# A change to a kernel

A Trainium2 kernel in raw Bass. Each change is traced through the code before it is run; then its result is given, and at the end why.

## The inputs

From the reference program:

~~~python
D_MODEL = 1024
BATCH = 1
SEQ = 512
DEPTH = 1
N_META = 16
BLOCK = 128
N_PAD = BLOCK - N_META
EPS = 1e-6
N_BRANCH = 4
SB_DIM = 64
SB_HEADS = D_MODEL // 128
SB_W = SB_HEADS * SB_DIM
RET_QK = 64
RET_V = 128
RET_HEADS = D_MODEL // 256
RET_QK_W = RET_HEADS * RET_QK
RET_V_W = RET_HEADS * RET_V
RW_DIM = 64
RW_HEADS = D_MODEL // 128
RW_W = RW_HEADS * RW_DIM
RW_W_LORA = 64
RW_A_LORA = 64
RW_V_LORA = 32
RW_G_LORA = 128
RW_IN = 3 * RW_W + RW_W_LORA + RW_A_LORA + RW_G_LORA
RW_LN_EPS = 64e-5
SW_DIM = 64
SW_QH = D_MODEL // 128
SW_KVH = SW_QH // 4
SW_G = SW_QH // SW_KVH
SW_Q_W = SW_QH * SW_DIM
SW_KV_W = SW_KVH * SW_DIM
WINDOW = 128
D_FF = 4 * D_MODEL
IN_SIZES = (SB_W, SB_W, SB_W,
            RET_QK_W, RET_QK_W, RET_V_W, RET_V_W,
            RW_IN,
            SW_Q_W, SW_KV_W, SW_KV_W,
            N_BRANCH * D_MODEL)
N_IN = 3 * SB_W + 2 * RET_QK_W + 2 * RET_V_W + RW_IN + SW_Q_W + 2 * SW_KV_W + N_BRANCH * D_MODEL
def setup_inputs(seed: int = 0) -> dict:
    key = jax.random.key(seed)
    keys = list(jax.random.split(key, 40))
    f32 = jnp.float32
    D = D_MODEL
    def nrm(shape, scale):
        return jax.random.normal(keys.pop(), shape, f32) * scale
    def gain(shape):
        return 1.0 + nrm(shape, 0.05)
    return {
        'x': nrm((BATCH, SEQ, D), 1.0),
        'meta': nrm((N_META, D), 1.0),
        'norm1_g': gain((DEPTH, D)),
        'w_in': nrm((DEPTH, D, N_IN), D ** -0.5),
        'rw_mu': jax.random.uniform(keys.pop(), (DEPTH, RW_IN), f32),
        'rw_w0': jax.random.uniform(keys.pop(), (DEPTH, RW_W), f32, -6.0, -1.0),
        'rw_w2': nrm((DEPTH, RW_W_LORA, RW_W), 0.5 * RW_W_LORA ** -0.5),
        'rw_a0': nrm((DEPTH, RW_W), 0.5),
        'rw_a2': nrm((DEPTH, RW_A_LORA, RW_W), 0.5 * RW_A_LORA ** -0.5),
        'rw_g2': nrm((DEPTH, RW_G_LORA, RW_W), RW_G_LORA ** -0.5),
        'rw_kk': 1.0 + nrm((DEPTH, RW_W), 0.1),
        'rw_ka': 1.0 + nrm((DEPTH, RW_W), 0.1),
        'rw_rk': nrm((DEPTH, RW_HEADS, RW_DIM), 0.1),
        'rw_ln_g': gain((DEPTH, RW_W)),
        'rw_ln_b': nrm((DEPTH, RW_W), 0.02),
        'rw_v0': nrm((DEPTH - 1, RW_W), 0.5),
        'rw_v1': nrm((DEPTH - 1, D, RW_V_LORA), D ** -0.5),
        'rw_v2': nrm((DEPTH - 1, RW_V_LORA, RW_W), 0.5 * RW_V_LORA ** -0.5),
        'sw_qn_g': gain((DEPTH, SW_DIM)),
        'sw_kn_g': gain((DEPTH, SW_DIM)),
        'sw_sink': nrm((DEPTH, SW_QH), 0.5),
        'p_sb': nrm((DEPTH, SB_W, D), SB_W ** -0.5),
        'p_ret': nrm((DEPTH, RET_V_W, D), RET_V_W ** -0.5),
        'p_rw': nrm((DEPTH, RW_W, D), RW_W ** -0.5),
        'p_sw': nrm((DEPTH, SW_Q_W, D), SW_Q_W ** -0.5),
        'w_o': nrm((DEPTH, D, D), D ** -0.5),
        'norm2_g': gain((DEPTH, D)),
        'w_up': nrm((DEPTH, D, D_FF), D ** -0.5),
        'w_down': nrm((DEPTH, D_FF, D), 0.5 * D_FF ** -0.5),
    }
def setup_inputs(seed=0):
    import zlib
    import numpy as np
    out = dict(_drawn_inputs(seed))
    spreads = {}
    factors = {'rw_w2': 8.0,
     'rw_kk': 2.827,
     'rw_ln_g': 4.39,
     'rw_ln_b': 8.0,
     'sw_qn_g': 8.0,
     'sw_kn_g': 8.0,
     'sw_sink': 8.0,
     'norm2_g': 2.855}
    for name, (base, spread) in spreads.items():
        noise = np.random.default_rng([zlib.crc32(name.encode()), seed]).standard_normal(out[name].shape)
        drawn = base * np.exp(spread * noise) if base else spread * noise
        out[name] = __import__('jax').numpy.asarray(drawn.astype(out[name].dtype))
    for name, factor in factors.items():
        out[name] = (out[name] * factor).astype(out[name].dtype)
    return out
~~~

## The kernel

This version passes the check below. Parts that the changes do not touch are left out, as marked.

~~~python
from contextlib import ExitStack
import numpy as np
import concourse.bass as bass
from concourse import mybir
ALU = mybir.AluOpType
ACT = mybir.ActivationFunctionType
AX = mybir.AxisListType
F32 = mybir.dt.float32
F32R = mybir.dt.float32r
P = 128
D = 1024
KD = D // P
T = 512
NB = T // P
N_META = 16
MB = 32
L = MB + T
# ... lines 18 to 21 left out
HD = 64
# ... lines 23 to 26 left out
CH = 64
NCHUNK = 1 + T // CH
LEVELS = 6
NEG = -1.0e30
# ... lines 31 to 40 stand in the diff
RET_POST_FILL = [(0, 1), (1, 2), (1, 2), (2, 2)]
SW_FILL = [(2, 2)] * 2 + [(2, 1)] * 4 + [(1, 1)] * 2
SW_END_FILL = 2
RAW_SLOTS = 3
W_SLOTS = 4
UW = KD * P
def proj_jobs(br):
    return [("proj", br, i) for i in range(KD)]
def gate_jobs(br):
    return [("gate", br, i) for i in range(KD)]
def av_jobs(name):
# ... lines 52 to 62 stand in the diff
PHASE_E = proj_jobs(BRANCH_RET) + gate_jobs(BRANCH_SW)
PHASE_O = [("wo", c, b) for c in range(4) for b in range(NB)]
FH = DFF // P // 2
# ... lines 66 to 69 left out
JOBS = (PHASE_C + PHASE_A + PHASE_B + PHASE_D + PHASE_E + proj_jobs(BRANCH_SW) + PHASE_O + up_jobs(0) +
        down_jobs(0) + up_jobs(1) + down_jobs(1))
JOB_NO = {j: n for n, j in enumerate(JOBS)}
def units_of(job):
# ... lines 74 to 85 stand in the diff
        return [("p", a, b // 2)]
    if kind == "wo":
        return [("w_o", 2 * a), ("w_o", 2 * a + 1)]
    if kind == "up":
        return [("w_up", a * FH + b)]
    c, kk = b
    return [("w_down", a * FH // 2 + kk, c)]
UNITS, UNIT_NO, LAST_JOB = [], {}, {}
for _n, _j in enumerate(JOBS):
    for _u in units_of(_j):
        if _u not in UNIT_NO:
            UNIT_NO[_u] = len(UNITS)
            UNITS.append(_u)
        LAST_JOB[UNIT_NO[_u]] = _n
NU = len(UNITS)
KIND_NO, _c = [], {}
# ... lines 102 to 112 stand in the diff
    for n, u in enumerate(UNITS):
        if u[0] == "p":
            m = ps[u[1]][0][:, 256 * u[2]:256 * u[2] + 256]
        elif u[0] == "w_down":
            m = w_down[0][256 * u[1]:256 * u[1] + 256, 512 * u[2]:512 * u[2] + 512]
        else:
            m = {"w_in": w_in, "w_o": w_o, "w_up": w_up}[u[0]][0][:, P * u[1]:P * u[1] + P]
# ... lines 120 to 167 left out
def build(nc, x, meta, weights, lora, consts, params, gain, out):
    with ExitStack() as ctx:
# ... lines 170 to 189 left out
        h_hi = place("h_hi", [P, KD, L], F32R)
        x_lo = place("x_lo", [P, KD, T], F32R, at=[cursor[0]])
        h_lo = place("h_lo", [P, KD, L], F32R)
        raw = place("raw", [P, RAW_SLOTS, UW])
        w_hi = place("w_hi", [P, W_SLOTS, UW], F32R)
        w_lo = place("w_lo", [P, W_SLOTS, UW], F32R)
# ... lines 196 to 276 left out
        rvm = place("ret_vm", [MB, T], at=at)
# ... lines 278 to 288 left out
        rv = place("ret_v", [P, NB, T], at=at)
# ... lines 290 to 295 left out
        dvmd = place("sw_vmd", [P, 2, 4, HD], at=at)
# ... lines 297 to 299 left out
        dq = place("sw_q", [P, 4, T], at=at)
        dk = place("sw_k", [P, L], at=at)
        dv = place("sw_v", [P, NB, P], at=at)
        assert at[0] <= ret_in_at
        dk2 = place("sw_k2", [P, 2, L], at=[ret_in_at])
        table_at = SBUF_BASE + 4 * CONST_AT["rw_mask"][0]
        assert [k for k in CONSTS][3:6] == ["rw_mask", "levels", "scan_keep"] and \
            CONST_AT["suffix"][0] - CONST_AT["rw_mask"][0] >= 2 * L
        dsq = place("sw_sq", [P, 2, L], at=[table_at])
        assert at[0] <= top
# ... lines 310 to 316 left out
        h2n = place("h2n", [P, NB, D], at=at)
        pst = ctx.enter_context(nc.psum_tensor("pst", [P, 8, 512], F32))
# ... lines 319 to 328 stand in the diff
        swap_in = [sem(f"swap_in{i}") for i in range(2)]
        xb_in = [sem(f"xb_in{b}") for b in range(NB)]
# ... lines 331 to 334 left out
        dense_done = sem("dense_done")
# ... lines 336 to 368 left out
        spill_out = [sem("spill_out0"), sem("spill_out1")]
        gates_in, ret_qk_in, sw_in = sem("gates_in"), sem("ret_qk_in"), sem("sw_in")
        ret_g_in, ret_v_in = sem("ret_g_in"), sem("ret_v_in")
# ... lines 372 to 417 left out
        def h_parts(b):
            if b == NB:
                return [(pst[:, 1, 0:KD * MB].rearrange("p (k c) -> p k c", k=KD), (slice(0, KD), slice(0, MB)), 3)]
            cols, n = slice(MB + P * b, MB + P * b + P), [1, 4, 6, 8][b]
            return [(pst[:, h_bank(b, i), :].rearrange("p (k c) -> p k c", k=4), (slice(4 * i, 4 * i + 4), cols), n + i)
                    for i in range(2)]
        def job_slot(n):
            return n % 2
# ... lines 426 to 588 left out
        def _(pool):
# ... lines 590 to 592 left out
            def low(upto_unit):
                while done[0] < min(upto_unit, NU):
                    u = done[0]
                    pool.wait_ge(hi_ready, u + 1)
                    nc.gpsimd.tensor_tensor(w_lo[:, u % W_SLOTS, :], raw[:, u % RAW_SLOTS, :],
                                            w_hi[:, u % W_SLOTS, :].bitcast(F32), ALU.subtract).then_inc(lo_ready, 1)
                    done[0] += 1
# ... lines 600 to 603 left out
            def sb_values():
                pool.wait_ge(pool_step, 1)
                pool.wait_ge(*emptied(JOB_NO[("av", 1, 0)]))
# ... lines 607 to 609 left out
            def keep_later(v, blocks):
                return nc.gpsimd.affine_select(out=v, in_=v, compare_op=ALU.is_gt, fill=0.0, base=0,
# ... lines 612 to 623 left out
            def sw_values():
                pool.wait_ge(yl_ready, 12)
                pool.wait_ge(zeros_ready, 4)
                nc.gpsimd.memset(dvmd[:], 0.0).then_inc(pool_step, 1)
# ... lines 628 to 634 stand in the diff
                nc.gpsimd.memset(rsz[:], 0.0).then_inc(zeros_ready, 1)
            piece = [FIRST_PIECE[len(PHASE_C)]]
            def pieces(k):
# ... lines 638 to 644 stand in the diff
                pieces(FIRST_PIECE.get(n + k, len(PIECES)) - FIRST_PIECE[n])
            low(UNIT_NO[units_of(PHASE_C[-1])[0]] + W_SLOTS)
            pool.wait_ge(rw_elem, 4)
            pool.wait_ge(table_in, 32)
            pieces(sum(RW_PREP_FILL))
# ... lines 650 to 660 left out
                        ALU.mult).then_inc(m_ready[g], 1)
            for b in range(NB + 1):
# ... lines 663 to 669 stand in the diff
                    pieces(fill["c1"][l] + fill["tu"][l])
                pieces(fill["f"] + fill["wz"] + fill["mn"] + fill["end"])
            pieces(sum(RW_NORM_FILL))
# ... lines 673 to 675 left out
            low(NU)
        @block.scalar
        def _(act):
# ... lines 679 to 684 left out
            def high(upto_unit):
                while units[0] < min(upto_unit, NU):
                    u = units[0]
                    act.wait_ge(raw_in[u % RAW_SLOTS], 16 * (u // RAW_SLOTS + 1))
                    if u >= W_SLOTS:
                        act.wait_ge(dense_done, LAST_JOB[u - W_SLOTS] + 1)
                    nc.scalar.activation(w_hi[:, u % W_SLOTS, :], raw[:, u % RAW_SLOTS, :], ACT.Copy)\
# ... lines 692 to 698 stand in the diff
            def token_scale(b):
                r, src = (P, xt[:, b, :]) if b < NB else (MB, xm[:])
# ... lines 701 to 704 left out
            def token_high(b):
                for src, dst, n in h_parts(b):
                    act.wait_ge(ht_done, n + 1)
                    A(h_hi[:, dst[0], dst[1]], src, ACT.Copy).then_inc(hhi_ready, 1)
# ... lines 709 to 711 left out
            high(1)
# ... lines 713 to 717 left out
            high(2)
            token_high(2)
            token_high(3)
            high(RAW_SLOTS)
            nc.scalar.preload_act_table_set("exp_and_others")
            act.wait_ge(par_ready, 4)
            def c_copy(i):
                n = JOB_NO[PHASE_C[i]]
                act.wait_ge(dense_done, n + 1)
                if i >= 3:
                    act.wait_ge(c_mixed, i - 2)
                A(halves(cbuf[:, i % 3, 1:L + 1]), pair(job_slot(n)), ACT.Copy).then_inc(c_copied, 1)
                after_job(n)
            def rw_prep(t):
# ... lines 732 to 748 left out
                if t == 3:
                    pieces(RW_PREP_FILL[0])
# ... lines 751 to 756 left out
            def pieces(k):
                for _ in range(k):
                    n, part, parts = PIECES[piece[0]]
                    if part == parts - 1:
                        job(n)
                    piece[0] += 1
            def jobs(k):
                n = PIECES[piece[0]][0]
                pieces(FIRST_PIECE.get(n + k, len(PIECES)) - FIRST_PIECE[n])
            def spill_job(n):
                kind, a, b = JOBS[n]
                i, s = SPILL_NO[n], job_slot(n)
                one, buf = pst[:, 2 * s, :], stage[:, i % 2, :]
                if i >= 2:
                    act.wait_ge(spill_out[i % 2], 16 * (i // 2))
                func, scale, rows, to = ACT.Copy, 1.0, P, spill[kind]
                if kind == "bk" or kind == "dk":
                    src, n_ = pair(s), L
                    buf_in = halves(buf)
                    dst = to[:, a, :] if kind == "bk" else to
                else:
# ... lines 778 to 790 stand in the diff
                A(buf_in, src, func, scale=scale).then_inc(spill_copied, 1)
                after_job(n)
                act.wait_ge(spill_copied, i + 1)
                act.dma_start(dst, buf[0:rows, 0:n_]).then_inc(spill_out[i % 2], 16)
# ... lines 795 to 801 stand in the diff
                swap_halves(1)
            def reload_late():
# ... lines 804 to 814 stand in the diff
                one, two = pst[:, 2 * s, :], pair(s)
                if kind in ("aq", "ak", "gate", "up") + SPILLED:
                    act.wait_ge(dense_done, n + 1)
                if kind in SPILLED:
                    spill_job(n)
                    return
                if kind == "aq":
                    A(sb_q[:, a, :], one, ACT.Copy, scale=float(HD) ** -0.5).then_inc(job_out[kind], 1)
                elif kind == "ak":
                    A(halves(sb_k[:, a, :]), two, ACT.Copy).then_inc(job_out[kind], 1)
                elif kind == "gate":
# ... lines 826 to 834 left out
                elif kind == "up":
# ... lines 836 to 840 left out
                    if a == 1 and b == 0:
                        act.wait_ge(dense_done, n)
# ... lines 843 to 857 left out
            def swap_halves(t):
                for to, at_ in ((slice(0, HD), slice(HD, P)), (slice(HD, P), slice(0, HD))):
                    act.dma_start(sb_kx[t % 2][to, :].rearrange("p (a b) -> p a b", a=2),
                                  sb_k[at_, t, MB:].rearrange("p (a b) -> p a b", a=2)[:, :, P:2 * P]).then_inc(swap_in[t % 2], 16)
                    act.dma_start(sb_qx[to, t % 2, :], sb_q[at_, t, P:T]).then_inc(swap_in[t % 2], 16)
# ... lines 863 to 892 left out
            def sb_end(grp):
                for t in (2 * grp, 2 * grp + 1):
                    act.wait_ge(o_done, t + 1)
                    if t == 0:
                        assert PIECES[piece[0]][0] >= y_free(BRANCH_SB)
                        act.wait_ge(dense_done, y_free(BRANCH_SB))
# ... lines 899 to 914 left out
            def ret_norm(h):
# ... lines 916 to 919 left out
                if h == 0:
                    assert PIECES[piece[0]][0] >= y_free(BRANCH_RET)
                    act.wait_ge(dense_done, y_free(BRANCH_RET))
                A(y_hi[:, h, :], ro[:, h, :], ACT.Copy).then_inc(yh_ready, 1)
            def sw_square(i):
                n, src = (T, dq[:, i - 1, :]) if i else (L, dk[:])
                if i == 0:
                    act.wait_ge(sw_in, 48)
# ... lines 928 to 939 left out
            def sw_keys():
                act.wait_ge(dn_ready, 1)
                act.wait_ge(ro_done, NB)
                for kv in range(2):
                    own, other = slice(HD * kv, HD * kv + HD), slice(HD - HD * kv, P - HD * kv)
                    act.dma_start(dk2[other, kv, :], dk[own, :]).then_inc(dk2_in, 16)
# ... lines 946 to 960 left out
            def sw_out(i):
                b, kv = i // 2, i % 2
                act.wait_ge(do_done, i + 1)
                o = pst[:, 6, P:3 * P].rearrange("p (t q) -> p t q", t=2)
                if i < YSW_STEPS:
                    A(ysw[:, 2 * kv:2 * kv + 2, P * b:P * b + P], o, ACT.Copy).then_inc(ysw_ready, 1)
                    return
                if i == YSW_STEPS:
                    assert PIECES[piece[0]][0] >= y_free(BRANCH_SW)
                    act.wait_ge(dense_done, y_free(BRANCH_SW))
                A(y_hi[:, 2 * kv:2 * kv + 2, P * b:P * b + P], o, ACT.Copy).then_inc(yh_ready, 1)
# ... lines 972 to 979 left out
            def merge_tile(k):
                if k == 0:
                    act.wait_ge(dense_done, JOB_NO[("gate", BRANCH_SW, KD - 1)] + 1)
                act.wait_ge(job_out["proj"], 3 * KD + k + 1)
                A(x_hi[:, k, :], merged[:, k, :], ACT.Copy, scale=0.5).then_inc(m_hi, 1)
            def norm2(b):
                if b == 0:
                    act.wait_ge(m_lo, KD)
# ... lines 988 to 991 left out
            def norm2_turn(b):
                for k in range(KD):
# ... lines 994 to 1007 left out
            pieces(RW_PREP_FILL[1])
            for b, (n, c0) in enumerate(rw_blocks):
                m = chunks_of(b)[0][2]
                act.wait_ge(tok_done, 4 * b + 1)
                A(FK[0:n, :, 0, :], pst[0:n, 4, :].rearrange("p (h d) -> p h d", h=RWH), ACT.Copy).then_inc(tok_act, 1)
# ... lines 1013 to 1019 stand in the diff
                        for to, at_, hs, bank in by_parity(b, g):
                            last = A(C1[to, hs, 0:m], two(pst[at_, bank, 0:128])[:, :, 0:m], ACT.Copy)
                        last.then_inc(c1_copied[g], 1)
                    pieces(fill["c1"][l] + fill["tu"][l])
                act.wait_ge(f_done, 2 * b + 1)
                for to, at_, hs, bank in by_parity(b, 0):
                    last = A(FK[to, hs, 1, :], two(pst[at_, bank, 0:128]), ACT.Copy)
                last.then_inc(f_copied[0], 1)
                act.wait_ge(wz_done, 2 * b + 2)
                for to, at_, hs, bank in by_parity(b, 1):
                    last = A(FK[to, hs, :, :], pst[at_, bank, 256:512].rearrange("p (h a d) -> p h a d", h=2, a=2),
                             ACT.Copy)
                last.then_inc(wz_ready[1], 1)
                pieces(fill["f"] + fill["wz"] + fill["mn"] + fill["end"])
                if b == 0:
                    continue
                for ci, (_, col, _) in enumerate(chunks_of(b)):
# ... lines 1037 to 1063 left out
        def _(dve):
# ... lines 1065 to 1141 left out
            def pieces(k):
                for _ in range(k):
                    n, part, parts = PIECES[piece[0]]
                    if part == parts - 1:
                        job(n)
                    piece[0] += 1
# ... lines 1148 to 1150 left out
            def job(n):
# ... lines 1152 to 1154 left out
                if kind in ("av", "proj", "wo"):
                    dve.wait_ge(dense_done, n + 1)
                if kind == "av":
                    cols = slice(2 * P * a, 2 * P * a + 2 * P)
                    if b == 0:
                        dve.wait_ge(yl_ready, 4)
                        V.tensor_copy(sb_vm[:, cols], pst[0:MB, 2 * s, 0:2 * P]).then_inc(job_out[kind], 1)
                    else:
                        V.tensor_copy(sb_v[:, b - 1, cols], pst[:, 2 * s, 0:2 * P]).then_inc(job_out[kind], 1)
# ... lines 1164 to 1175 left out
                elif kind == "wo":
                    dve.wait_ge(x2_in, 16)
                    dst = x2[:, b, 2 * P * a:2 * P * a + 2 * P]
                    V.tensor_tensor(dst, pst[:, 2 * s, 0:2 * P], dst, ALU.add).then_inc(job_out[kind], 1)
# ... lines 1180 to 1186 left out
                elif kind == "down":
                    c, kk = b
                    if kk == FH // 2 - 1:
                        dve.wait_ge(dense_done, n + 1)
                        for blk in range(NB):
                            dst = x2[:, blk, T * c:T * c + T]
                            V.tensor_tensor(dst, pst[:, down_bank(c, blk), :], dst, ALU.add)\
                                .then_inc(job_out["down"], 1)
            def sb_keys():
                dve.wait_ge(zeros_ready, 3)
                dve.wait_ge(*all_out("ak", ("ak", 3, 0)))
# ... lines 1198 to 1229 left out
            def sb_end(grp):
                for t in (2 * grp, 2 * grp + 1):
                    dve.wait_ge(yh_ready, y_count(BRANCH_SB) + t + 1)
# ... lines 1233 to 1239 stand in the diff
                                    C("ret_qdec", P * t, P * t + P).unsqueeze(1).broadcast_to([P, NB, P]),
                                    ALU.mult).then_inc(rqd_ready, 1)
                dve.wait_ge(tanh_done, 3)
                V.scalar_tensor_tensor(out=rg[:], in0=rth[:], scalar=1.0, in1=rg[:], op0=ALU.add, op1=ALU.mult)
            def ret_scores(b):
                n = P if b else MB
                dve.wait_ge(rkt_done, b + 1)
                V.tensor_tensor(rkd[0:n], pst[0:n, 4, 0:2 * P].rearrange("p (h d) -> p h d", h=RETH),
                                C("ret_kdec" if b else "ret_kdec_meta", rows=n).unsqueeze(2).broadcast_to([n, RETH, HD]),
# ... lines 1249 to 1255 left out
            def ret_out(b):
                if b < NB:
# ... lines 1258 to 1262 left out
                    for h in range(RETH):
                        r = slice(HD * (h % 2), HD * (h % 2) + HD)
# ... lines 1265 to 1282 left out
            def sw_keys():
                dve.wait_ge(dn_ready, 1)
                dve.wait_ge(ro_done, NB)
                for kv in range(2):
                    own = slice(HD * kv, HD * kv + HD)
                    V.tensor_copy(dk2[own, kv, :], dk[own, :]).then_inc(keys_copied, 1)
            def sw_scores(i):
                b, kv = i // 2, i % 2
# ... lines 1291 to 1326 left out
            def sw_out(i):
                b, kv = i // 2, i % 2
                if i < YSW_STEPS:
                    return
                ts, cols = slice(2 * kv, 2 * kv + 2), slice(P * b, P * b + P)
# ... lines 1332 to 1346 left out
            def norm2_low(b):
                for k in range(KD):
                    if k % 4 == 0:
                        dve.wait_ge(h2hi_ready, KD * b + k + 4)
# ... lines 1351 to 1434 left out
            for t in range(4):
# ... lines 1436 to 1444 left out
                dve.wait_ge(post_done, 3 * t + 3)
                V.tensor_tensor(y, y, pst[:, 6, :], ALU.mult).then_inc(yf_ready, 1)
# ... lines 1447 to 1453 stand in the diff
                ret_scores=ret_scores, ret_out=ret_out, ret_norm=ret_norm, sw_norm=sw_norm, sw_keys=sw_keys,
                sw_scores=sw_scores, sw_probs=sw_probs, sw_turn=sw_turn, sw_out=sw_out,
                merge_tile=merge_tile, norm2=norm2, norm2_low=norm2_low))
        @block.tensor
        def _(pe):
            M = nc.tensor.matmul
            def wslice(tile, u, k):
                return tile[:, u % W_SLOTS, P * k:P * k + P]
            def product3(out, terms, first=True, final=True):
                for i, ((lh, ll), (rh, rl)) in enumerate(terms):
                    M(out, lh, rh, start=(first and i == 0), stop=False)
                    M(out, lh, rl, start=False, stop=False)
                    last = M(out, ll, rh, start=False, stop=(final and i == len(terms) - 1))
                return last
            def up_product(s, u, k, toks):
                return product3(pst[:, 2 * s, toks], [((wslice(w_hi, u, k), wslice(w_lo, u, k)),
                                                       (x_hi[:, k, toks], x_lo[:, k, toks]))], k == 0, k == KD - 1)
            def job_begin(n, emptied_before=True):
                s = job_slot(n)
                if n >= 2 and emptied_before:
                    pe.wait_ge(*emptied(n - 2))
                pe.wait_ge(lo_ready, UNIT_NO[units_of(JOBS[n])[-1]] + 1)
                return s
            def feature_job(job, cols, part=0, parts=1):
                n = JOB_NO[job]
# ... lines 1479 to 1487 stand in the diff
                        last = product3(pst[:, 2 * s + i, 0:c1 - c0],
                                        [((wslice(w_hi, u, k), wslice(w_lo, u, k)),
                                          (h_hi[:, k, c0:c1], h_lo[:, k, c0:c1]))], k == 0, k == KD - 1)
                if part == parts - 1:
                    last.then_inc(dense_done, 1)
# ... lines 1493 to 1498 left out
            def token_turn(b):
                pe.wait_ge(hn_ready, TOKEN_ORDER.index(b) + 1)
                for k in range(KD):
# ... lines 1502 to 1507 left out
                    if k == KD - 1 or k == 3 and b < NB:
# ... lines 1509 to 1546 left out
            def pieces(k):
                for _ in range(k):
                    n, part, parts = PIECES[piece[0]]
                    job(n, part, parts)
                    piece[0] += 1
            def jobs(k):
                n = PIECES[piece[0]][0]
                pieces(FIRST_PIECE.get(n + k, len(PIECES)) - FIRST_PIECE[n])
            def job(n, part, parts):
                kind, a, b = JOBS[n]
                u = UNIT_NO[units_of(JOBS[n])[0]]
                if kind in ("aq", "bq", "bg", "dq", "gate", "rgate"):
# ... lines 1559 to 1576 stand in the diff
                    us = u % W_SLOTS
                    ws = [slice(2 * P * k + P * (b % 2), 2 * P * k + P * (b % 2) + P) for k in range(4)]
                    product3(pst[:, 2 * s, :], [((w_hi[:, us, ws[k]], w_lo[:, us, ws[k]]), (y_hi[:, k, :], y_lo[:, k, :]))
                                                for k in range(4)]).then_inc(dense_done, 1)
                elif kind == "wo":
                    s = job_begin(n)
                    us = u % W_SLOTS
                    toks = slice(P * b, P * b + P)
                    for k in range(KD):
                        if a == b == 0:
                            pe.wait_ge(m_lo, k + 1)
                        last = product3(pst[:, 2 * s, 0:2 * P].rearrange("p (a f) -> p a f", a=2),
                                        [((x_hi[:, k, toks], x_lo[:, k, toks]),
                                          (w_hi[:, us:us + 2, P * k:P * k + P], w_lo[:, us:us + 2, P * k:P * k + P]))],
                                        k == 0, k == KD - 1)
                    last.then_inc(dense_done, 1)
                elif kind == "up":
                    if a == 1 and b < 2:
                        pe.wait_ge(job_out["down"], 4)
                        s = job_begin(n, emptied_before=False)
                    elif a == 0 and b < 2:
                        s = job_slot(n)
                    else:
                        s = job_begin(n)
                    toks = slice(T // 2 if a == 0 and b < 2 else 0, T)
                    for k in range(KD):
                        if a == b == 0:
                            pe.wait_ge(h2lo_ready, KD * (NB - 1) + k + 1)
                        last = up_product(s, u, k, toks)
                    last.then_inc(dense_done, 1)
                elif kind == "down":
# ... lines 1608 to 1612 left out
                    us = u % W_SLOTS
                    for j in range(2):
                        f = 2 * kk + j
                        ws = slice(T * j, T * j + T)
                        for blk in range(NB):
# ... lines 1618 to 1620 left out
                            toks = slice(P * blk, P * blk + P)
# ... lines 1622 to 1624 left out
                    last.then_inc(dense_done, 1)
# ... lines 1626 to 1696 left out
            def sb_o(h):
# ... lines 1698 to 1703 left out
                if h == 1:
                    pe.wait_ge(*all_out("av", ("av", 1, NB)))
# ... lines 1706 to 1718 left out
                        last.then_inc(o_done, 1)
            def ret_scores(b):
# ... lines 1721 to 1727 stand in the diff
                for t in range(2):
                    last = nc.tensor.transpose(pst[0:n, 4, P * t:P * t + P], rk[:, t, toks], ident)
                last.then_inc(rkt_done, 1)
                if b:
                    if b > 1:
                        pe.wait_ge(rsc_ready, 2 * (b - 1))
                    for h in range(RETH):
                        r = slice(HD * (h % 2), HD * (h % 2) + HD)
                        last = M(pst[:, 5 + h % 2, P * (h // 2):P * (h // 2) + P], rk[r, h // 2, toks],
                                 rq[r, h // 2, P * (b - 1):P * b], start=True, stop=True)
                    last.then_inc(rs_done, 1)
            def ret_out(b):
                n, c0 = rw_blocks[b]
# ... lines 1741 to 1747 stand in the diff
                                 rkd[0:n, h, :], vv[:, P * h:P * h + P], start=True, stop=True)
                    last.then_inc(rkv_done, 1)
                if b:
# ... lines 1751 to 1755 left out
                    for h in range(RETH):
                        o = pst[:, 7 if b % 2 else 1, P * h:P * h + P]
                        M(o, rv[:, b - 1, P * h:P * h + P], rsc[:, h, :], start=True, stop=False)
# ... lines 1759 to 1773 left out
            def sw_scores(i):
                b, kv = i // 2, i % 2
# ... lines 1776 to 1812 left out
            def sw_out(i):
                b, kv = i // 2, i % 2
                pe.wait_ge(dpt_act, i + 1)
                pe.wait_ge(dpt_dve, i + 1)
                if i == 0:
                    pe.wait_ge(sw_in, 48)
# ... lines 1819 to 1835 left out
            def up_early(i):
                n = JOB_NO[("up", 0, i)]
                s = job_begin(n)
                pe.wait_ge(h2lo_ready, 2 * KD)
                for k in range(KD):
                    up_product(s, UNIT_NO[units_of(JOBS[n])[0]], k, slice(0, T // 2))
            def norm2_turn(b):
                pe.wait_ge(h2n_ready, b + 1)
                if b >= 2:
                    pe.wait_ge(h2lo_ready, KD * (b - 1))
                for k in range(KD):
# ... lines 1847 to 1849 left out
            pieces(RW_PREP_FILL[0])
            kksum(3)
            pieces(RW_PREP_FILL[1])
            def places(b, g):
                return [(rows, out_rows_of(b, h)[ci], h) for t in (2 * g, 2 * g + 1)
                        for ci, (rows, _, _) in enumerate(chunks_of(b)) for h in (2 * t, 2 * t + 1)]
            pe.wait_ge(rw_elem, 4)
            for b, (n, c0) in enumerate(rw_blocks):
                toks = slice(c0, c0 + n)
                chunks = chunks_of(b)
                m = chunks[0][2]
                for q, tile in enumerate((lambda t: KR[:, t, 0, toks], lambda t: RV[:, t, toks],
                                          lambda t: KH[:, t, toks], lambda t: BH[:, t, toks])):
# ... lines 1863 to 1866 left out
                        pe.wait_ge(yy_copied, 2 * (b - 1))
                    for t in range(4):
# ... lines 1869 to 1874 stand in the diff
                    for ab, keys in ((0, KH), (1, BH)):
                        for t in (2 * g, 2 * g + 1):
                            for par_ in range(2):
                                r = slice(HD * par_, HD * par_ + HD)
                                o = 256 * (t % 2) + 128 * ab
                                for rows, col, _ in chunks:
                                    last = M(pst[rows, 4 + 2 * g + par_, o:o + 128]
# ... lines 1882 to 1885 left out
                    if g == 0:
                        pieces(fill["score"])
                for l in range(levels_of[b]):
                    step = level0[b] + l
                    for g in range(2 if l else 0):
                        pe.wait_ge(m_ready[g], step + 1)
                        pe.wait_ge(x_ready[g], step)
                        for rows, out_rows, h in places(b, g):
                            o = CH * (h % 4 // 2)
                            last = M(pst[out_rows, 4 + 2 * g + h % 2, o:o + m], MM[rows, step % 2, h, 0:m],
                                     TT[rows, h, 0:m], start=True, stop=True)
                        last.then_inc(c1_done[g], 1)
                    pieces(fill["c1"][l])
                    for g in range(2 if l else 0):
                        pe.wait_ge(c1_copied[g], step - b)
                        for rows, out_rows, h in places(b, g):
# ... lines 1902 to 1948 left out
                for ci, (_, col, _) in enumerate(chunks):
# ... lines 1950 to 1958 left out
                    if ci == 0:
                        for t in range(4):
                            for own in range(2):
                                for cj, (rows, _, _) in enumerate(chunks):
                                    for par_ in range(2):
                                        h = 2 * t + par_
                                        dst = pst[HD * par_:HD * par_ + HD, 6 + cj, CH * t:CH * t + CH]
# ... lines 1966 to 1999 left out
def host_layout(inp):
# ... lines 2001 to 2003 left out
    cols = []
# ... lines 2005 to 2026 left out
~~~

## The check

Each version is built for the chip and then run in the instruction-level simulator with its race detector on. The run must end, and the outputs must be finite and agree with the reference within bounds. A version can fail by a data race, a semaphore race, a deadlock, NaN or inf, wrong values, a read of memory that it has not written, or a refusal by the build. The simulator fills memory that was never written with NaN and refuses most reads of bytes that still belong to an earlier tile. The race detector takes semaphore waits and drains, with what follows from them, as order. Queue order serves between TensorE's matmuls and transposes, except in the row-tile case below; on another engine it does not order a compute instruction's write after an earlier compute instruction's read, whatever the distance. It also counts as data races, when nothing orders them, two engines on one PSUM bank and 32-partition quadrant, reads included; two matmuls from different row tiles of one tiling mode into one bank and quadrant; and two Pool instructions in which different Q7 cores both read or both write the same 16 partitions, the cores being counted from each operand's start partition. A wait on an engine's compute instruction covers its earlier compute instructions. Most reads of SBUF or PSUM bytes last written under another tensor's name are refused, padding included.

## Change 1, to the kernel above

~~~diff
--- before.py
+++ after.py
@@ -31,10 +31,10 @@
 AQ, AK, AV, BQ, BK, BV, BG, CIN, DQ, DK, DV, GZ = 0, 4, 8, 12, 14, 16, 20, 24, 38, 42, 43, 44
 CR, CK, CV, CWA, CG = 0, 4, 8, 12, 13
 BRANCH_SB, BRANCH_RET, BRANCH_RW, BRANCH_SW = 0, 1, 2, 3
-RW_FILL = [dict(score=1, c1=[1, 1, 1, 1, 1], tu=[0, 1, 1, 1, 1], f=0, wz=0, mn=0, end=0)] + \
-          [dict(score=1, c1=[1] * 6, tu=[0, 1, 1, 1, 1, 1], f=0, wz=0, mn=0, end=1)] * NB
-RW_PREP_FILL = [2, 4]
-RW_NORM_FILL = [1, 1, 1, 2]
+RW_FILL = [dict(tok=1, score=2, c1=[1, 1, 1, 1, 1], tu=[0, 1, 1, 2, 2], f=1, wz=1, mn=1, end=2)] + \
+          [dict(tok=1, score=2, c1=[1, 1, 1, 1, 1, 1], tu=[0, 2, 2, 2, 2, 2], f=1, wz=1, mn=1, end=3)] * NB
+RW_PREP_FILL = [4, 8]
+RW_NORM_FILL = [2, 2, 2, 4]
 SB_FILL = [(2, 0)] * 7 + [(2, 2)]
 SB_E = 3
 RET_FILL = [(2, 1)] * 5
@@ -52,11 +52,13 @@
     return [(name, pair, blk) for pair in range(2) for blk in range(NB + 1)]
 PHASE_C = [("c", i, 0) for i in (CWA, CG)] + [("c", i, 0) for i in (CK, CR, CV)] + \
           [("c", i + t, 0) for t in range(1, 4) for i in (CK, CR, CV)]
-SPILLED = ("rgate", "bq", "bk", "bv", "bg", "dq", "dk", "dv")
+SPILLED = ("rgate", "bq", "bk", "bv", "bg", "dq", "dk", "bdv")
 PHASE_A = [("bq", t, 0) for t in range(2)] + [("bk", t, 0) for t in range(2)] + \
-          [("rgate", BRANCH_RW, i) for i in range(KD)] + av_jobs("bv") + \
-          [("bg", t, 0) for t in range(4)] + \
-          [("dq", t, 0) for t in range(4)] + [("dk", 0, 0)] + [("dv", 0, b) for b in range(NB + 1)] + \
+          [("rgate", BRANCH_RW, i) for i in range(KD)] + \
+          [("bv", 0, b) for b in range(NB + 1)] + [("bg", 0, 0)] + \
+          [("bdv", 0, b) for b in range(NB + 1)] + \
+          [("bg", t, 0) for t in range(1, 4)] + \
+          [("dq", t, 0) for t in range(4)] + [("dk", 0, 0)] + \
           [("ak", t, 0) for t in range(4)] + [("aq", t, 0) for t in range(4)]
 PHASE_B = av_jobs("av") + proj_jobs(BRANCH_RW) + gate_jobs(BRANCH_SB)
 PHASE_D = proj_jobs(BRANCH_SB) + gate_jobs(BRANCH_RET)
@@ -74,12 +76,14 @@
     kind, a, b = job
     if kind == "c":
         return [("w_in", CIN + a)]
-    if kind in ("aq", "ak", "bq", "bk", "bg", "dq", "dk", "dv"):
-        base = {"aq": AQ, "ak": AK, "bq": BQ, "bk": BK, "bg": BG, "dq": DQ, "dk": DK, "dv": DV}[kind]
+    if kind in ("aq", "ak", "bq", "bk", "bg", "dq", "dk"):
+        base = {"aq": AQ, "ak": AK, "bq": BQ, "bk": BK, "bg": BG, "dq": DQ, "dk": DK}[kind]
         return [("w_in", base + a)]
     if kind in ("av", "bv"):
         base = {"av": AV, "bv": BV}[kind]
         return [("w_in", base + 2 * a), ("w_in", base + 2 * a + 1)]
+    if kind == "bdv":
+        return [("w_in", BV + 2), ("w_in", BV + 3), ("w_in", DV)]
     if kind in ("gate", "rgate"):
         return [("w_in", GZ + KD * a + b)]
     if kind == "proj":
@@ -102,11 +106,16 @@
 for _j in JOBS:
     KIND_NO.append(_c.get(_j[0], 0))
     _c[_j[0]] = KIND_NO[-1] + 1
-PIECES = [(n, i, k) for n, j in enumerate(JOBS) for k in [2 if j[0] in ("aq", "ak", "bq", "bk", "bg", "dq", "dk", "gate", "rgate") else 1]
-          for i in range(k)]
+PARTS = {**dict.fromkeys(("aq", "ak", "bq", "bk", "bg", "dq", "dk", "rgate"), 4), "bv": 2, "bdv": 3, "gate": 2}
+PIECES = [(n, i, PARTS.get(j[0], 1)) for n, j in enumerate(JOBS) for i in range(PARTS.get(j[0], 1))]
 FIRST_PIECE = {n: i for i, (n, part, _) in enumerate(PIECES) if part == 0}
 SPILL_NO = {n: i for i, n in enumerate(n for n, j in enumerate(JOBS) if j[0] in SPILLED)}
 assert all(UNIT_NO[units_of(j)[0]] % 2 == 0 for j in JOBS if j[0] in ("av", "bv", "wo"))
+assert UNIT_NO[("w_in", BV + 2)] % W_SLOTS + 3 <= W_SLOTS
+def converted_after(n):
+    us = units_of(JOBS[n])
+    more = {"bv": 2, "bdv": 1}.get(JOBS[n][0], 0) if n == LAST_JOB[UNIT_NO[us[0]]] else 0
+    return UNIT_NO[us[0]] + W_SLOTS + more
 def pack_weights(w_in, p_sb, p_ret, p_rw, p_sw, w_o, w_up, w_down):
     ps = (p_sb, p_ret, p_rw, p_sw)
     out = np.empty((NU, P, UW), np.float32)
@@ -319,10 +328,10 @@
         def scratch(name, shape):
             return nc.dram_tensor("wait_" + name, shape, F32).ap()
         spill = {"rgate": scratch("gate", (P, KD, T)), "bq": scratch("ret_q", (P, 2, T)),
-                 "bk": scratch("ret_k", (P, 2, L)), "bv": scratch("ret_v", (P, NB, T)),
-                 "bvm": scratch("ret_vm", (MB, T)), "bg": scratch("ret_g", (P, 4, T)),
+                 "bk": scratch("ret_k", (P, 2, L)), "bv": scratch("ret_v", (P, NB, 2 * P)),
+                 "bvm": scratch("ret_vm", (MB, 2 * P)), "bg": scratch("ret_g", (P, 4, T)),
                  "dq": scratch("sw_q", (P, 4, T)), "dk": scratch("sw_k", (P, L)),
-                 "dv": scratch("sw_v", (P, NB, P)), "dvm": scratch("sw_vm", (MB, P))}
+                 "bdv": scratch("ret_sw_v", (P, NB, 3 * P)), "bdvm": scratch("ret_sw_vm", (MB, 3 * P))}
         def sem(name):
             return ctx.enter_context(nc.semaphore(name))
         const_in, table_in = sem("const_in"), sem("table_in")
@@ -628,7 +637,7 @@
                 pool.wait_ge(pool_step, 2)
                 for kv in range(2):
                     for j in range(4):
-                        pool.dma_start(dvmd[MB * j:MB * j + MB, kv, j, :], spill["dvm"][:, HD * kv:HD * kv + HD])\
+                        pool.dma_start(dvmd[MB * j:MB * j + MB, kv, j, :], spill["bdvm"][:, 2 * P + HD * kv:2 * P + HD * kv + HD])\
                             .then_inc(sw_vmd_ready, 16)
             def ret_prep():
                 pool.wait_ge(yl_ready, 8)
@@ -638,7 +647,7 @@
                 for _ in range(k):
                     n, part, parts = PIECES[piece[0]]
                     if part == parts - 1:
-                        low(UNIT_NO[units_of(JOBS[n])[0]] + W_SLOTS)
+                        low(converted_after(n))
                     piece[0] += 1
             def jobs(k):
                 n = PIECES[piece[0]][0]
@@ -663,7 +672,7 @@
                 fill = RW_FILL[b]
                 level_mask(b, 0)
                 level_mask(b, 1)
-                pieces(fill["score"])
+                pieces(fill["tok"] + fill["score"])
                 for l in range(levels_of[b]):
                     if 1 <= l < levels_of[b] - 1:
                         level_mask(b, l + 1)
@@ -692,7 +701,7 @@
                         .then_inc(hi_ready, 1)
                     units[0] += 1
             def after_job(n):
-                high(UNIT_NO[units_of(JOBS[n])[0]] + W_SLOTS)
+                high(converted_after(n))
             A = nc.scalar.activation
             act.dma_start(gain_row[:], gain).then_inc(gain_in, 16)
             nc.scalar.preload_act_table_set("natural_log_exp_and_others")
@@ -778,13 +787,12 @@
                     n_ = T
                     if kind == "rgate":
                         func, scale, dst = ACT.Tanh, 0.5, to[:, b, :]
-                    elif kind in ("bv", "dv"):
-                        n_ = 2 * P if kind == "bv" else P
-                        cols = slice(n_ * a, n_ * a + n_)
+                    elif kind in ("bv", "bdv"):
+                        n_ = 2 * P if kind == "bv" else 3 * P
                         if b:
-                            dst = to[:, b - 1, cols]
+                            dst = to[:, b - 1, :]
                         else:
-                            rows, dst = MB, spill[kind + "m"][:, cols]
+                            rows, dst = MB, spill[kind + "m"]
                     else:
                         dst = to[:, a, :]
                     src, buf_in = one[0:rows, 0:n_], buf[0:rows, 0:n_]
@@ -795,7 +803,7 @@
             def reload_early():
                 act.wait_ge(yl_ready, 4)
                 for i in range(2):
-                    act.wait_ge(spill_out[i], 16 * (len(SPILL_NO) // 2))
+                    act.wait_ge(spill_out[i], 16 * ((len(SPILL_NO) + 1 - i) // 2))
                 act.dma_start(gate_t[:], spill["rgate"]).then_inc(gates_in, 16)
                 act.wait_ge(*all_out("aq", ("aq", 3, 0)))
                 swap_halves(0)
@@ -804,11 +812,13 @@
                 act.wait_ge(yl_ready, 8)
                 act.dma_start(rk[:], spill["bk"]).then_inc(ret_qk_in, 16)
                 act.dma_start(rq[:], spill["bq"]).then_inc(ret_qk_in, 16)
-                act.dma_start(rvm[:], spill["bvm"]).then_inc(ret_qk_in, 16)
+                act.dma_start(rvm[:, 0:2 * P], spill["bvm"]).then_inc(ret_qk_in, 16)
+                act.dma_start(rvm[:, 2 * P:], spill["bdvm"][:, 0:2 * P]).then_inc(ret_qk_in, 16)
                 act.dma_start(rg[:], spill["bg"]).then_inc(ret_g_in, 16)
-                act.dma_start(rv[:], spill["bv"]).then_inc(ret_v_in, 16)
-                for tile, name in ((dq, "dq"), (dk, "dk"), (dv, "dv")):
-                    act.dma_start(tile[:], spill[name]).then_inc(sw_in, 16)
+                act.dma_start(rv[:, :, 0:2 * P], spill["bv"]).then_inc(ret_v_in, 16)
+                act.dma_start(rv[:, :, 2 * P:], spill["bdv"][:, :, 0:2 * P]).then_inc(ret_v_in, 16)
+                for tile, kept in ((dq, spill["dq"]), (dk, spill["dk"]), (dv, spill["bdv"][:, :, 2 * P:])):
+                    act.dma_start(tile[:], kept).then_inc(sw_in, 16)
             def job(n):
                 kind, a, b = JOBS[n]
                 s = job_slot(n)
@@ -1013,7 +1023,7 @@
                 act.wait_ge(tok_done, 4 * b + 2)
                 A(VT[0:n, :], pst[0:n, 5, :], ACT.Copy).then_inc(tok_act, 1)
                 fill = RW_FILL[b]
-                pieces(fill["score"])
+                pieces(fill["tok"] + fill["score"])
                 for l in range(levels_of[b]):
                     for g in range(2 if l else 0):
                         act.wait_ge(c1_done[g], level0[b] - b + l)
@@ -1233,7 +1243,7 @@
                     V.tensor_tensor(y_lo[:, t, :], pst[:, 1 + 2 * (t % 2), :], y_hi[:, t, :].bitcast(F32),
                                     ALU.subtract).then_inc(yl_ready, 1)
             def ret_gate():
-                dve.wait_ge(ret_qk_in, 48)
+                dve.wait_ge(ret_qk_in, 64)
                 for t in range(2):
                     V.tensor_tensor(rqd[:, t, :].rearrange("p (b i) -> p b i", b=NB),
                                     rq[:, t, :].rearrange("p (b i) -> p b i", b=NB),
@@ -1447,7 +1457,7 @@
                 dve.wait_ge(yh_ready, t + 1)
                 if t == 0:
                     for i in range(2):
-                        dve.wait_ge(spill_out[i], 16 * (len(SPILL_NO) // 2))
+                        dve.wait_ge(spill_out[i], 16 * ((len(SPILL_NO) + 1 - i) // 2))
                 V.tensor_tensor(y_lo[:, t, :], y, y_hi[:, t, :].bitcast(F32), ALU.subtract).then_inc(yl_ready, 1)
             run_after_rw(pieces, jobs, dict(
                 sb_keys=sb_keys, sb_meta=sb_meta, sb_soft=sb_soft, sb_sums=sb_sums, sb_end=sb_end, ret_gate=ret_gate,
@@ -1479,9 +1489,10 @@
                 s = job_begin(n) if part == 0 else job_slot(n)
                 u = UNIT_NO[units_of(job)[0]]
                 for i, (c0, c1) in enumerate(cols):
-                    if len(cols) == parts == 2 and i != part:
+                    p, of = (part, parts) if len(cols) == 1 else (part - parts // 2 * i, max(parts // 2, 1))
+                    if not 0 <= p < of:
                         continue
-                    ks = range(KD) if len(cols) == 2 else range(KD * part // parts, KD * (part + 1) // parts)
+                    ks = range(KD * p // of, KD * (p + 1) // of)
                     for k in ks:
                         if n == 0:
                             pe.wait_ge(hlo_ready, 4 + 4 * i + k // 4)
@@ -1559,18 +1570,18 @@
                     feature_job(JOBS[n], [(MB, L)], part, parts)
                 elif kind in ("ak", "bk", "dk"):
                     feature_job(JOBS[n], ALL, part, parts)
-                elif kind in ("av", "bv", "dv"):
-                    s = job_begin(n)
+                elif kind in ("av", "bv", "bdv"):
+                    s = job_begin(n) if part == 0 else job_slot(n)
                     r, toks = (P, slice(MB + P * (b - 1), MB + P * b)) if b else (MB, slice(0, MB))
                     us = u % W_SLOTS
-                    if kind == "dv":
-                        o = pst[0:r, 2 * s, 0:P]
-                        wsl = lambda w, k: wslice(w, u, k)
-                    else:
-                        o = pst[0:r, 2 * s, 0:2 * P].rearrange("p (a f) -> p a f", a=2)
-                        wsl = lambda w, k: w[:, us:us + 2, P * k:P * k + P]
-                    product3(o, [((h_hi[:, k, toks], h_lo[:, k, toks]), (wsl(w_hi, k), wsl(w_lo, k)))
-                                 for k in range(KD)]).then_inc(dense_done, 1)
+                    nu = len(units_of(JOBS[n]))
+                    o = pst[0:r, 2 * s, 0:P * nu].rearrange("p (a f) -> p a f", a=nu)
+                    wsl = lambda w, k: w[:, us:us + nu, P * k:P * k + P]
+                    last = product3(o, [((h_hi[:, k, toks], h_lo[:, k, toks]), (wsl(w_hi, k), wsl(w_lo, k)))
+                                        for k in range(KD * part // parts, KD * (part + 1) // parts)],
+                                    part == 0, part == parts - 1)
+                    if part == parts - 1:
+                        last.then_inc(dense_done, 1)
                 elif kind == "proj":
                     s = job_begin(n)
                     pe.wait_ge(yl_ready, y_count(a) + 4)
@@ -1721,7 +1732,7 @@
                 n, c0 = rw_blocks[b]
                 toks = slice(c0, c0 + n)
                 if b == 0:
-                    pe.wait_ge(ret_qk_in, 48)
+                    pe.wait_ge(ret_qk_in, 64)
                     pe.wait_ge(yl_ready, y_count(BRANCH_RET))
                 else:
                     pe.wait_ge(rstate, 4 * b)
@@ -1741,7 +1752,7 @@
                 if b < NB:
                     pe.wait_ge(rkd_ready, b + 1)
                     if b == 0:
-                        pe.wait_ge(ret_v_in, 16)
+                        pe.wait_ge(ret_v_in, 32)
                     vv = rv[:, b - 1, :] if b else rvm[:]
                     for h in range(RETH):
                         last = M(pst[HD * (h % 2):HD * (h % 2) + HD, 4, 2 * P + P * (h // 2):3 * P + P * (h // 2)],
@@ -1869,6 +1880,7 @@
                         last = nc.tensor.transpose(pst[0:n, 4 + q, P * t:P * t + P], tile(t), ident)
                     last.then_inc(tok_done, 1)
                 fill = RW_FILL[b]
+                pieces(fill["tok"])
                 pe.wait_ge(tok_act, 2 * b + 2)
                 pe.wait_ge(tok_dve, 2 * b + 2)
                 for g in range(2):
~~~

### Trace

1. Hunks in order.
 - Fill tables grow and gain a `tok` key.
 - `PHASE_A`: second `bv` pair and `dv` merge into `bdv`, placed after `bg` 0.
 - `units_of`: `bdv` has three units.
 - `PARTS`, `PIECES`, a slot assert, `converted_after` (conversion of `w_hi`/`w_lo`).
 - DRAM scratch shapes: `bv`, `bvm`, `bdv`, `bdvm`.
 - Pool: `dvmd` source slice, `low(converted_after(n))`, `tok+score`.
 - Act: `high(converted_after(n))`, the spill branch, the `spill_out` totals, split reloads into `rvm`, `rv`, `dv`, and `tok+score`.
 - DVE: `ret_qk_in` 64, `spill_out` totals.
 - PE: `feature_job` split, `bv`/`bdv` in parts, waits of 64 and 32, `pieces(fill["tok"])`.

2. Unit numbers. C takes 0..13, `bq` 14-15, `bk` 16-17, `rgate` 18-25, `bv` 26-27, `bg` 0 28, `bdv` 29-31, `bg` 1..3 32-34, `dq` 35-38, `dk` 39, `ak` 40-43, `aq` 44-47, `av` 48-51. `bdv` sits in slots 1,2,3: 29 % 4 + 3 = 4, so the new assert holds. `bv` starts at 26, `av` at 48 and 50, and `w_o` at an even unit as before, since A keeps 34 units. The build asserts close.

3. Do the fills match the pieces? A has 8+8+32+10+4+15+12+16+4+16+16 = 141. The fills give 12 + 19 + 4·25 + 10 = 141 (block 0: 1+2+5+6+1+1+1+2; others: 1+2+6+10+1+1+1+3). Phase B therefore begins where `run_after_rw` expects. PE runs `tok` and `score` separately; act and Pool take the sum, so their cursors agree.

4. Conversions, `high(converted_after(n))`:
 - `bv` b=0..3 give `high(30)`; unit 29 needs `LAST_JOB[25]`, the last `rgate`, which is done.
 - `bv` 4 gives 26+4+2 = 32; units 30 and 31 need `LAST_JOB[26]` and `[27]`, both that same job.
 - `bdv` 0 gives 33; unit 32 needs `bg` 0, done.
 - `bdv` 4 gives 34; unit 33 needs unit 29's last job, itself.
 - `bg` 1 gives 36; units 34 and 35 need `bdv` 4.

 No wait points to a later job. `w_lo` is safe too: Pool follows `hi_ready`, which follows `dense_done`. Raw slots: unit 33 needs the subtraction of 30, and 31 that of 28; Pool's list puts each at an earlier job. The sync loads are left out.

5. Can PE stall in a fill on something act or Pool reaches only later? Every A job has at least two pieces, so a job starting at piece p needs n-2, finished at p-3 or earlier.
 - `tok`/`score` offsets 0..2: p-3 lies in the preceding block, which act emptied before `tok_act`.
 - `f`, `wz`, `mn` are offsets 19..21 in a later block: p-3 is 16..18, inside level 5, which act handles before waiting on `f_done`.
 - `c1[l]`: three earlier is a previous act group. `tu` follows `c1_copied`, after which act runs pieces freely.

 Units: `bv` 0 needs 27, converted after the `rgate` of unit 24 at p-5; `bdv` 0 needs 31, converted after `bv` 4 at p-5; `bg` 2 needs 33 from `bdv` 4, p-5. Even if Pool's `level_mask(b, 0)` waits for block b's scores, p-5 is before that block for offsets 0..2. The PE positions of `f`, `wz`, `mn` and `end` are left out. The old `end=1` already held a whole `bv` job (old piece 28), so that placement does not cycle with act's order.

6. `feature_job`. For a `c` job called with parts 1 and two column ranges: `parts // 2` is 0, so p = 0, of = 1, and both ranges run whole. For `ak`, parts 4: i=0 takes parts 0,1 and i=1 takes parts 2,3, each half covering k 0..3 then 4..7; `k == 0` and `k == KD - 1` hit once per range. For `aq` each part takes two k. `last` is always set, and the increment comes on the final part.

7. `bdv` on PE: k ranges 0..1, 2..4, 5..7. `start` is true only in part 0's first matmul, `stop` only in the last. Does a matmul between parts clear its bits? The Trainium skill (PSUM) says a starting matmul clears the whole bank in the quadrants it writes. The printed interleaved work (`pst[rows, 4 + 2 * g + ...]`, `4 + q`, `6 + cj`) uses banks 4..7, while jobs use 0..3. No clear. The width 384 fits a bank. `w[:, us:us + nu, ...]` gives [P, 3, 128] against `o` [r, 3, 128], so shapes agree.

8. Spill values. `bv` writes [P, 256] to `to[:, b - 1, :]`; `bdv` writes [P, 384]; b = 0 writes 32 rows to `spill[kind + "m"]`, and the key `bdvm` exists. `rv[:, :, 2 * P:]` reads `bdv` columns 0..255, which are units BV+2 and BV+3, heads 2 and 3. `dv` reads 256..383, DV. `dvmd` reads 256 + 64·kv. All columns have writers.

9. Counts. There are 31 spills: 16 even, 15 odd. `(31 + 1 - i) // 2` gives 16 and 15, so both waits equal the final totals. The last spill ends at A piece 109 of 141, before the normalisation that waits. Reloads follow `yl_ready`, whose first increment follows DVE's waits on both totals; Pool's `yl_ready` 12 inherits that. `ret_qk_in` receives four DMAs, 64, `ret_v_in` two, 32, and `sw_in` three, 48. The Trainium skill (DMA) says only the full increment means landed; each printed wait asks for the full total.

10. Do `ak`/`aq` copies come earlier over RW memory that may be shared? Block 4 starts at 106. `ak` 0 covers 109..112 and ends at level 1's `tu`, the same act group as before (old 57-58). `ak` 1 ends in level 3 instead of level 2, and `aq` 0 moves from level 5 to after `f`. Nothing is earlier. `ak` still ends before `f`, so its bank pair is not held into the normalisation.

11. Parity: A drops from 44 jobs to 39, so later jobs swap slots 0 and 1. Printed users treat both alike: `y_lo` uses banks 1 and 3, and `ret_out` banks 1 and 7, while later jobs touch only banks 0 and 2. The `up` pair without `emptied` covers both slots behind `job_out["down"]` 4. `down_bank` and its waits are left out; nothing printed relies on an even start.

12. Weighing: no printed line fails. The riskiest new access is the three-unit `bdv` read of `w_hi`/`w_lo` slots 1..3. `pe.wait_ge(lo_ready, UNIT_NO[units_of(JOBS[n])[-1]] + 1)` orders it after writing, and `LAST_JOB` with `dense_done` guards the overwrite. The residual risk is the parity flip against unseen bank lines. A pass is forecast.

Verdict before the run: it passes the check (chance of passing: 80 in 100).

### Result

The version passed the check. It also gave the right result on a Trainium2 chip.

## Why change 1 passed

A near version deadlocked:

~~~text
DeadlockException: Deadlock detected!
simulate(): machine quiescent with 58 timeline(s) still parked — deadlock:
  core 0 I-1495: parked on SemWait { wait: SyncWait { sync_type: semaphore, id: 147, ant_name: Some("c1_done0"), wait_mode: sem_ge_imm, wait_value: Some(10), wait_reg: None }, receive_overhead_ns: 8 }
  core 0 I-241: parked on SemWait { wait: SyncWait { sync_type: semaphore, id: 113, ant_name: Some("lo_ready"), wait_mode: sem_ge_imm, wait_value: Some(31), wait_reg: None }, receive_overhead_ns: 0 }
[cut]
~~~

From that version to this one:

~~~diff
--- before.py
+++ after.py
@@ -56,6 +56,7 @@
 PHASE_A = [("bq", t, 0) for t in range(2)] + [("bk", t, 0) for t in range(2)] + \
           [("rgate", BRANCH_RW, i) for i in range(KD)] + \
-          [("bv", 0, b) for b in range(NB + 1)] + [("bdv", 0, b) for b in range(NB + 1)] + \
-          [("bg", t, 0) for t in range(4)] + \
+          [("bv", 0, b) for b in range(NB + 1)] + [("bg", 0, 0)] + \
+          [("bdv", 0, b) for b in range(NB + 1)] + \
+          [("bg", t, 0) for t in range(1, 4)] + \
           [("dq", t, 0) for t in range(4)] + [("dk", 0, 0)] + \
           [("ak", t, 0) for t in range(4)] + [("aq", t, 0) for t in range(4)]
@@ -114,6 +115,6 @@
 def converted_after(n):
     us = units_of(JOBS[n])
-    three_free = len(us) == 3 and n == LAST_JOB[UNIT_NO[us[0]]]
-    return UNIT_NO[us[-1 if three_free else 0]] + W_SLOTS
+    more = {"bv": 2, "bdv": 1}.get(JOBS[n][0], 0) if n == LAST_JOB[UNIT_NO[us[0]]] else 0
+    return UNIT_NO[us[0]] + W_SLOTS + more
 def pack_weights(w_in, p_sb, p_ret, p_rw, p_sw, w_o, w_up, w_down):
     ps = (p_sb, p_ret, p_rw, p_sw)
~~~

The easiest place to break is `bdv`, the first job that needs three units at once. `job_begin` makes PE wait for `lo_ready` at `UNIT_NO[units_of(JOBS[n])[-1]] + 1`, while `high` and `low` convert ahead only after finished jobs.

In the near version `bdv` held units 28, 29 and 30, so its first job needed `lo_ready` 31. The last `bv` job has two units, so `three_free` was false and conversion stopped at 26 + 4 = 30, that is through unit 29. Unit 30 would come only after the `bdv` job that was waiting for it. The message shows I-241, Sync's wait before it loads unit 33, parked on `lo_ready` 31, so conversion had stopped at 30, matching this count; that wait and the wait on `c1_done0` are likely followers of the stopped PE.

Here `bg` 0 takes unit 28 and `bdv` takes 29 to 31. `{"bv": 2, "bdv": 1}` lets the last `bv` job convert to 32, through unit 31, four `bg` pieces before `bdv` starts. The overwritten slots belong to units 26 and 27, whose last reader is that same job, and `act.wait_ge(dense_done, LAST_JOB[u - W_SLOTS] + 1)` guards them. The deciding rule comes from the code: a unit must be converted at a point that does not wait for its first user to finish.

The trace in hindsight. The forecast was right. Step 4 decided it, with step 5: the last `bv` job gives `high(32)`, so units 30 and 31 are ready before `bdv` 0, and no conversion waits on a later job. Recounted, the 141 pieces, the 31 spills (16 and 15) and the units 29 to 31 hold.

Step 11 is false where it says "later jobs touch only banks 0 and 2": `down` jobs accumulate four full-width blocks in `pst[:, down_bank(c, blk), :]`, which need four banks.

Step 5 left the PE placement of `f`, `wz`, `mn` and `end` open and argued from the old `end=1`; step 4 left the sync loads open, and step 11 `down_bank`. The simulator pass settles these for the checker, and the chip run gave the right result.

To carry over. When a job is widened to need more weight units under a convert-ahead scheme, check that its last unit is converted by an earlier job, and that the slot it overwrites is already free by then.
